# A change to a kernel

A Trainium2 kernel in Tile. Each change is traced through the code before it is run; then its result is given, and at the end why.

## The inputs

From the reference program:

~~~python
D_MODEL = 1024
BATCH = 1
SEQ = 512
DEPTH = 2
CHUNK = 64
N_META = 16
N_HEADS = 8
N_KV_HEADS = 2
HEAD_DIM = 128
KV_GROUP = N_HEADS // N_KV_HEADS
ATTN_WIDTH = N_HEADS * HEAD_DIM
IDX_HEADS = 8
IDX_DIM = 64
TOPK_MAX = 256
Q_BLOCK = 64
ROPE_THETA = 10000.0
RNN_WIDTH = D_MODEL
RNN_BLOCKS = 8
RNN_BLOCK_DIM = RNN_WIDTH // RNN_BLOCKS
RNN_CONV = 4
LRU_C = 8.0
CONV_WIDTH = D_MODEL
CONV_KERNEL = 31
D_FF = -(-8 * D_MODEL // (3 * 256)) * 256
N_BRANCH = 3
NORM_EPS = 1e-6
IN_SPLITS = (
    N_HEADS * HEAD_DIM,
    N_KV_HEADS * HEAD_DIM,
    N_KV_HEADS * HEAD_DIM,
    IDX_HEADS * IDX_DIM,
    IDX_DIM,
    IDX_HEADS,
    RNN_WIDTH,
    RNN_WIDTH,
    2 * CONV_WIDTH,
    N_BRANCH * D_MODEL,
)
IN_WIDTH = sum(IN_SPLITS)
DEPTH_2 = 1
GRID_W = 64
HEAD_DIM_2 = 64
ATTN_W = N_HEADS * HEAD_DIM_2
NA_WIN_H = 8
NA_WIN_W = 16
SSM_W = 512
SSM_GROUP = 16
SSM_GROUPS = SSM_W // SSM_GROUP
SSM_STATE = 64
N_DIR = 2
DT_MIN = 1e-3
DT_MAX = 1e-1
LAMBDA_RE_MAX = -1e-4
def setup_inputs(seed=0):
    out = dict(first_inputs(seed))
    for name, value in second_inputs(seed + 1).items():
        if name != "x":
            out[name + "_2"] = value
    return out
def setup_inputs(seed=0):
    import zlib
    import numpy as np
    out = dict(_drawn_inputs(seed))
    spreads = {}
    factors = {'mix_norm_g': 4.162,
     'q_norm_g': 8.0,
     'k_norm_g': 8.0,
     'rnn_ba': 8.0,
     'rnn_bx': 8.0,
     'conv_dw_b': 4.627,
     'conv_ln_g': 7.586,
     'conv_ln_b': 8.0,
     'ffn_norm_g': 4.947,
     'ffn1_norm_2': 4.015,
     'mix_norm_2': 6.203,
     'na_rpb_2': 64.0,
     'ssm_lam_re_2': 64.0,
     'ssm_lam_im_2': 38.976,
     'ssm_log_dt_2': 41.424,
     'ssm_b_re_2': 55.72,
     'ssm_b_im_2': 55.424,
     'ssm_c_re_2': 55.44,
     'ssm_c_im_2': 55.184,
     'ssm_glu_b_2': 200.0,
     'ffn2_norm_2': 15.692,
     'ple_norm_2': 200.0,
     'ple_w_gate_2': 29.28,
     'p_2': 7.408,
     'ple_w_proj_2': 7.397}
    for name, (base, spread) in spreads.items():
        noise = np.random.default_rng([zlib.crc32(name.encode()), seed]).standard_normal(out[name].shape)
        drawn = base * np.exp(spread * noise) if base else spread * noise
        out[name] = __import__('jax').numpy.asarray(drawn.astype(out[name].dtype))
    for name, factor in factors.items():
        out[name] = (out[name] * factor).astype(out[name].dtype)
    return out
~~~

## The kernel

This version passes the check below. Parts that the changes do not touch are left out, as marked.

~~~python
# ... lines 1 to 6 stand in the diff
from concourse import mybir
from concourse._compat import with_exitstack
import concourse._compat as _compat
def _warn_once_fixed(msg, *args, **kwargs):
    kwargs.pop("level", None)
_compat.warn_once_per_call_stack = _warn_once_fixed
# ... lines 13 to 22 left out
OP = mybir.AluOpType
PSUM = bass.MemoryType.PSUM
DRAM = bass.MemoryType.DRAM
D = 1024
KB = 8
S = 512
NM = 16
T1 = S + NM
# ... lines 31 to 33 left out
HD = 128
NH = 8
QTILES = [(0, 80, 80), (80, 128, 208), (208, 128, 336), (336, 128, 464), (464, 64, 528)]
KBLK = [(0, 128), (128, 128), (256, 128), (384, 128), (512, 16)]
IDX_SCALE = (8 ** -0.5) * (64 ** -0.5)
# ... lines 39 to 44 stand in the diff
    def tables(n, dim):
        inv = np.power(f(10000.0), -np.arange(0, dim, 2, dtype=f) / f(dim)).astype(f)
        ang = (np.arange(n, dtype=f)[:, None] * inv[None, :]).astype(f)
        return np.cos(ang).T.astype(f), np.sin(ang).T.astype(f)
    c, s = tables(T1, 128)
    ca = np.concatenate([c, c], 0)
    sa = np.concatenate([-s, s], 0)
    c, s = tables(T1, 64)
# ... lines 53 to 61 left out
    for ty, (c0, k0) in enumerate(((0, 0), (16, 8), (48, 32))):
# ... lines 63 to 77 left out
def segs(n):
    return [(0, 264), (264, 264)] if n == 528 else [(0, n)]
def v2(ap, n):
    return ap.rearrange("p (a t) -> p a t", a=2) if n == 528 else ap
class Net:
# ... lines 83 to 90 left out
        self.ps = P("ps", 1, space=PSUM)
# ... lines 92 to 94 left out
        self.pm = self.pmx.enter_context(tc.tile_pool(name="m1", bufs=1))
# ... lines 96 to 98 left out
    def tl(self, pool, shape, dt, tag, bufs):
        self.uid += 1
        return pool.tile(shape, dt, tag=tag, name=f"{tag}{self.uid}", bufs=bufs)
    TAGS1 = {"br": (T1, 16), "cv": (T1 + 30, 9), "L": (T1 + 3, 8), "S": (T1, 5), "r": (T1 + 3, 2)}
    TAGS2 = {"br": (S, 16), "X": (S, 16), "S": (S, 7)}
    def big(self, tag, dt=F32):
        if tag == "n":
            return self.tl(self.pn, [128, T1], dt, "n", 16)
        w, b = self.tags[tag]
        return self.tl(self.pm, [128, w], dt, tag, b)
    def mm(self):
        return self.tl(self.ps, [128, 2, 512], F32, "mm", 2)
    def pss(self):
        return self.tl(self.ps, [128, 512], F32, "s", 3)
# ... lines 113 to 123 left out
    def run_low(self, g, d):
        with self.low(d):
            for _ in g:
                pass
# ... lines 128 to 144 left out
        for key, ap, k0, kb, c0, w, perm in chunks:
# ... lines 146 to 148 left out
        self.raw = {}
        self.nload = self.nsplit = self.npc = 0
        self.ready = {}
    def _load(self):
        key, ap, k0, kb, c0, w, perm = self.chunks[self.nload]
        raw = self.tl(self.pw, [128, 8, 128], F32, "raw", RAW)
        src = ap[k0 * 128:(k0 + kb) * 128, c0:c0 + w].rearrange("(k p) c -> p k c", p=128)
        self.nc.sync.dma_start(raw[:, :kb, :w], src)
        self.raw[self.nload] = raw
        self.nload += 1
    def _split(self):
        nc = self.nc
        key, ci, kb, m0, w, perm = self.pieces[self.nsplit]
        while self.nload <= ci:
            self._load()
        raw = self.raw[ci]
        hi = self.tl(self.pw, [128, 8, 128], F32R, "whi", HI)
        lo = self.tl(self.pw, [128, 8, 128], F32R, "wlo", LO)
        if perm:
            for h in range(2):
                src = raw[:, :, m0 + 64 * h:m0 + 64 * h + 64].rearrange("p k (a d) -> p k a d", a=2)
                dst = lambda t: t.rearrange("p k (a h d) -> p k a h d", a=2, h=2)[:, :, :, h]
                nc.scalar.activation(dst(hi), src, AF.Copy)
                nc.vector.tensor_tensor(dst(lo), src, dst(hi).bitcast(F32), op=OP.subtract)
        else:
            src = raw[:, :kb, m0:m0 + w]
            nc.scalar.activation(hi[:, :kb, :w], src, AF.Copy)
            nc.vector.tensor_tensor(lo[:, :kb, :w], src, hi[:, :kb, :w].bitcast(F32), op=OP.subtract)
        self.ready[self.nsplit] = (hi, lo, kb, w)
        self.nsplit += 1
        while self.nload < min(len(self.chunks), ci + RAW):
            self._load()
    def piece(self, key):
        with self.hot(400 if self.npc else 0):
            while self.nsplit < min(self.npc + AHEAD, len(self.pieces)):
                self._split()
        assert self.pieces[self.npc][0] == key, (self.pieces[self.npc][0], key)
        r = self.ready.pop(self.npc)
# ... lines 187 to 205 stand in the diff
    def split(self, src, n, tag, scale=None):
        nc = self.nc
        th, tl = tag if isinstance(tag, tuple) else (tag, tag)
        hi, lo = self.big(th, F32R), self.big(tl, F32R)
        if scale is None:
            nc.scalar.activation(hi[:, :n], src, AF.Copy)
            nc.vector.tensor_tensor(lo[:, :n], src, hi[:, :n].bitcast(F32), op=OP.subtract)
        else:
            if isinstance(scale, float):
                nc.scalar.activation(hi[:, :n], src, AF.Copy, scale=scale)
            else:
                nc.scalar.activation(hi[:, :n], src, AF.Identity, scale=scale)
            nc.vector.scalar_tensor_tensor(lo[:, :n], src, scale, hi[:, :n].bitcast(F32),
                                           op0=OP.mult, op1=OP.subtract)
        return hi, lo
    def rsqrt(self, v, y, t):
        nc = self.nc
# ... lines 223 to 232 stand in the diff
        p = self.pss()
        for i in range(nb):
            w = min(128, n - 128 * i)
            nc.tensor.matmul(p[:w, i:i + 1], acc[:, 128 * i:128 * i + w], self.ones[:, 0:1],
                             start=True, stop=True)
        st = self.tl(self.pc, [128, 3, 8], F32, "tst", 2)
        v, y, t = st[:, 0, :nb], st[:, 1, :nb], st[:, 2, :nb]
        nf = n // 128
        if nf < nb:
            nc.vector.memset(v, 1.0)
            w = n - 128 * nf
            nc.vector.tensor_scalar(v[:w, nf:nb], p[:w, nf:nb], scale, EPS, op0=OP.mult, op1=OP.add)
        nc.vector.tensor_scalar(v[:, :nf], p[:, :nf], scale, EPS, op0=OP.mult, op1=OP.add)
        self.rsqrt(v, y, t)
        return y, st
    def bcast_row(self, y, n, out):
        nc = self.nc
        nb = -(-n // 128)
        for i0 in range(0, nb, 4):
            p = self.pss()
            c0, c1 = 128 * i0, min(n, 128 * (i0 + 4))
# ... lines 254 to 258 left out
    def second_pool(self):
        self.pmx.close()
        self.pmx = ExitStack()
        self.pm = self.pmx.enter_context(self.tc.tile_pool(name="m2", bufs=1, reuse_waits="tile"))
        self.tags = self.TAGS2
    def norm_new(self, n, gcol, tags, otag="n"):
        nm = type("Nm", (), {})()
        nm.n, nm.g, nm.tags, nm.otag = n, gcol, tags, otag
        nm.hg, nm.src = [], []
        nm.acc = None
        return nm
    def norm_feed(self, nm, h, hg=None):
# ... lines 271 to 274 left out
        if nm.acc is None:
            nm.acc = self.tl(self.pn, [128, T1], F32, "acc", 1)
            nc.scalar.activation(nm.acc[:, :n], h[:, :n], AF.Square)
        else:
            sq = self.big("S")
            nc.scalar.activation(sq[:, :n], h[:, :n], AF.Square)
            nc.vector.tensor_tensor(nm.acc[:, :n], nm.acc[:, :n], sq[:, :n], op=OP.add)
    def norm_stat(self, nm):
        nm.y, _ = self.token_stat(nm.acc, nm.n, 1.0 / D)
        nm.R = self.tl(self.pn, [128, T1], F32, "R", 1)
        nm.out = []
    def norm_rows(self, nm):
        self.bcast_row(nm.y, nm.n, nm.R)
    def norm_hooks(self, nm):
        return [lambda: self.norm_stat(nm), lambda: self.norm_rows(nm)]
# ... lines 290 to 296 stand in the diff
    def setup(self):
        nc, a, pc = self.nc, self.a, self.pc
        T = lambda shape, dt, name: pc.tile(shape, dt, tag=name, name=name, bufs=1)
        self.ident = T([128, 128], F32, "ident")
        nc.sync.dma_start(self.ident, a["c_ident"])
# ... lines 302 to 304 left out
        nc.vector.memset(self.omean, 1.0 / D)
    def load_x(self, nm):
        nc, a = self.nc, self.a
        xt = []
        for hf in range(2):
            for i in range(4):
                t = self.big("cv" if hf == 0 else "L")
# ... lines 312 to 314 left out
            if hf == 0:
                ms = [self.big("cv") for _ in range(2)]
# ... lines 317 to 322 stand in the diff
                                self.ident[:16, :16])
        for k in range(KB):
            p = self.pss()
            for i in range(4):
                nc.tensor.transpose(p[:, 128 * i:128 * i + 128], xt[4 * (k // 4) + i][:, 128 * (k % 4):128 * (k % 4) + 128],
# ... lines 328 to 334 stand in the diff
        nc = self.nc
        eng = eng or nc.gpsimd
        out = {}
        total = sum(ap.shape[0] * (ap.shape[1] // 128) for _, ap in rows)
        dst = self.pc.tile([128, total], F32, tag=name, name=name, bufs=1)
        flat = []
        c = 0
        for key, ap in rows:
            kb = ap.shape[1] // 128
            n = ap.shape[0] * kb
            out[key] = dst[:, c:c + n]
            flat.append((ap.rearrange("r (k p) -> (r k) p", p=128), n, c))
            c += n
        i0 = 0
        while i0 < total:
            w = min(128, total - i0)
            st = self.tl(self.pn, [128, 128], F32, "pstage", 1)
            for ap, n, c in flat:
                lo, hi = max(c, i0), min(c + n, i0 + w)
# ... lines 354 to 399 left out
    def rnn_rate(self, pr, pool):
        nc = self.nc
        lam = pr["rnn_lambda"]
        s = self.tl(pool, [128, 6, 8], F32, "rate", 1)
        y, e, z, z2, q, d = (s[:, i] for i in range(6))
        nc.vector.tensor_scalar(y, lam, -1.0, None, op0=OP.mult)
        nc.vector.tensor_tensor(d, lam, y, op=OP.min)
        self.exp_small(d, e, pool, 8)
        nc.vector.tensor_scalar(d, e, 2.0, None, op0=OP.add)
        nc.vector.reciprocal(d, d)
        nc.vector.tensor_tensor(z, e, d, op=OP.mult)
        nc.vector.tensor_tensor(z2, z, z, op=OP.mult)
        nc.vector.tensor_scalar(q, z2, 1.0 / 17, 1.0 / 15, op0=OP.mult, op1=OP.add)
        for i in (13, 11, 9, 7, 5, 3, 1):
            nc.vector.tensor_tensor(q, q, z2, op=OP.mult)
            nc.vector.tensor_scalar(q, q, 1.0 / i, None, op0=OP.add)
        nc.vector.tensor_tensor(q, q, z, op=OP.mult)
        nc.vector.tensor_scalar(y, y, 0.0, None, op0=OP.max)
        cq = self.pc.tile([128, 2, 8], F32, tag="cq", name=f"cq{self.l}", bufs=1)
        nc.vector.scalar_tensor_tensor(cq[:, 0], q, 2.0, y, op0=OP.mult, op1=OP.add)
        nc.vector.tensor_scalar(cq[:, 1], cq[:, 0], -4.0, None, op0=OP.mult)
        nc.vector.tensor_scalar(cq[:, 0], cq[:, 0], 2.0, None, op0=OP.mult)
        return cq
    def mix_chunks(self, l):
        w = self.a["w_in"][l]
        ch = []
        A = lambda key, c0, wd=256, perm=False: ch.append((key, w, 0, 8, c0, wd, perm))
        A("qi", 1536, 256, True)
        A("qi", 1792, 256, True)
        A("ki", 2048, 72)
        def cv(c):
            A("cvg", 4168 + 1024 + 256 * c)
            A("cva", 4168 + 256 * c)
        def branch(b, name, w):
            for c in range(0, 1024, 128 * w):
# ... lines 435 to 442 stand in the diff
        for c in range(4):
            if c == 0:
                cv(3)
            else:
                A("gt", 6216 + 256 * (c - 1))
                if c == 3:
                    A("gt", 6216 + 256 * 3)
            if c < 3:
                A("q", 256 * c + 256)
# ... lines 452 to 454 left out
        for k in (0, 0, 0, 0, 1, 1, 1, 0, 1, 0, 0, 0, 1, 1, 1, 1):
            j = done[k]
# ... lines 457 to 463 stand in the diff
    def mix(self, l):
        nc, a, pc = self.nc, self.a, self.pc
        self.l = l
        pr = self.pr
        n = T1
        off = 0 if l == 0 else NM
        no = n - off
        pm = self.pm
        L = lambda: self.big("L")
        SS = lambda: self.big("S")
        nm = self.nm
        half = self.cs["half"]
        tab = self.tl(pm, [128, 2, T1], F32, "tab", 1)
        nc.sync.dma_start(tab, a["c_rope"][:, 0:2])
        cvs = [self.big("cv") for _ in range(9)]
        ti = cvs[5:7]
        for j in range(2):
            nc.sync.dma_start(ti[j][:, :n], a["c_rope"][:, 2 + j])
# ... lines 482 to 494 stand in the diff
            nc.scalar.activation(q[64:128], p[0:64], AF.Copy)
# ... lines 496 to 508 stand in the diff
        kd, ks = SS(), SS()
        for q in range(4):
            nc.scalar.activation(kd[32 * q:32 * q + 32, :n], kw[32 * (q // 2):32 * (q // 2) + 32, :n], AF.Copy)
            nc.scalar.activation(ks[32 * q:32 * q + 32, :n], kw[32 * (1 - q // 2):32 * (1 - q // 2) + 32, :n], AF.Copy)
        nc.vector.tensor_tensor(kd[:, :n], kd[:, :n], ti[0][:, :n], op=OP.mult)
        nc.vector.tensor_tensor(ks[:, :n], ks[:, :n], ti[1][:, :n], op=OP.mult)
        nc.vector.tensor_tensor(kd[:, :n], kd[:, :n], ks[:, :n], op=OP.add)
# ... lines 516 to 521 stand in the diff
            q0, nq, _ = qt[i]
# ... lines 523 to 534 stand in the diff
        nc.vector.tensor_scalar(pr["conv_dw_w"], pr["conv_dw_w"], 0.5, None, op0=OP.mult)
        gs = pc.tile([128, 1], F32, tag="gs", name=f"gs{l}", bufs=1)
        nc.scalar.activation(gs[0:64], pr["q_norm_g"][64:128, :], AF.Copy)
        nc.scalar.activation(gs[64:128], pr["q_norm_g"][0:64, :], AF.Copy)
        masks = []
        m0 = self.tl(pm, [128, 80], BF, "mk0", 1)
# ... lines 541 to 546 left out
        def score(i):
            q0, nq, ln = qt[i]
            work = self.tl(pm, [128, ln], F32, f"work{i}", 1)
            works.append(work)
# ... lines 551 to 568 stand in the diff
            for pair in ((1, 2), (3, 4)):
                for i in pair:
                    nq, ln = qt[i][1:]
                    if nq == 128:
                        nc.vector.memset(works[i - 1][:64, ln - 64:ln], -1e38)
                for r in range(16):
                    ms = {}
                    for i in pair:
                        nq, work = qt[i][1], works[i - 1]
                        ms[i] = self.tl(pm, [128, 8], F32, "m8", 4)
                        nc.vector.max(out=ms[i][:nq], in_=work[:nq])
                    for i in pair:
                        nq, work = qt[i][1], works[i - 1]
                        nc.vector.match_replace(out=work[:nq], in_to_replace=ms[i][:nq], in_values=work[:nq],
                                                imm_value=-3e38)
                for i in pair:
                    nq, work = qt[i][1], works[i - 1]
# ... lines 586 to 592 stand in the diff
            y = cvs[j - 1]
            ys.append(y)
            f = nc.vector.tensor_scalar(y[:, :no], u[:, off + 30:off + 30 + no], w[:, 30 * 8 + j:30 * 8 + j + 1],
                                    pr["conv_dw_b"][:, j:j + 1], op0=OP.mult, op1=OP.add)
            if last[0] is not None:
                self.after(f, last[0])
            for t in range(30):
                last[0] = nc.vector.scalar_tensor_tensor(y[:, :no], u[:, off + t:off + t + no],
                                                         w[:, t * 8 + j:t * 8 + j + 1], y[:, :no], op0=OP.mult, op1=OP.add)
                yield 0.69
# ... lines 603 to 611 stand in the diff
                o = self.block("cva", xs, n)
                u = cvs[2 * c + e]
# ... lines 614 to 626 stand in the diff
            raw, sq, sw = L(), L(), L()
# ... lines 628 to 640 stand in the diff
                nc.scalar.activation(sw[0:64, :n], raw[64:128, :n], AF.Copy)
                nc.scalar.activation(sw[64:128, :n], raw[0:64, :n], AF.Copy)
                y, _ = self.token_stat(sq, n, 1.0 / HD)
                nc.vector.tensor_tensor(raw[:, :n], raw[:, :n], tab[:, 0], op=OP.mult)
                nc.vector.tensor_tensor(sw[:, :n], sw[:, :n], tab[:, 1], op=OP.mult)
                nc.vector.tensor_tensor(raw[:, :n], raw[:, :n], sw[:, :n], op=OP.add)
                kr[g] = (raw, y)
            yield
            for g in range(2):
                raw, y = kr[g]
                rk = L()
                self.bcast_row(y, n, rk)
                k = self.tl(pm, [128, T1], F32, "kk", 2)
# ... lines 654 to 658 left out
            for g in range(2):
                raw = vr[g]
# ... lines 661 to 667 left out
                nc.scalar.activation(vt[:16, 4, 128 * g:128 * g + 128], p[:16, :128], AF.Copy)
                yield
        fk = finish_keys()
        for c in (1, 2):
            for _ in conv_in(c):
                next(fk, None)
        merged = []
        def gates(c):
            for e in range(2):
                o = self.block("gt", xs, no, off)
                mg = self.tl(self.pn, [128, T1], F32, "h", 8)
                nc.scalar.activation(v2(mg[:, :no], no), self.pv(o, no), AF.Tanh, scale=0.5)
                merged.append(mg)
# ... lines 681 to 696 stand in the diff
        heads = {}
        def queries(c):
            qs, sqs = [], []
            for e in range(2):
                o = self.block("q", xs, no, off)
                sq = L()
                nc.scalar.activation(v2(sq[:, :no], no), self.pv(o, no), AF.Square)
                sw = L()
                q = L()
                rope(o, tab[:, 0], tab[:, 1], q, no, off, sw)
                qs.append(q)
                sqs.append(sq)
                if e == 0:
                    yield
            ps = self.pss()
# ... lines 712 to 726 left out
        def scores(it):
# ... lines 728 to 730 left out
            q0, nq, ln = qt[i]
# ... lines 732 to 734 left out
            if ln <= 512:
                pt = self.pss()
                nc.tensor.matmul(pt[:nq, :ln], qx, kk[g][:, :ln], start=True, stop=True)
                nc.vector.tensor_tensor_reduce(out=sc[:nq, :ln], in0=pt[:nq, :ln], in1=masks[i][:nq, :ln],
                                               scale=1.0, scalar=-3e38, op0=OP.add, op1=OP.max,
# ... lines 740 to 755 left out
        def turn(it):
            q0, nq, ln = qt[it["i"]]
            nb = -(-ln // 128)
            pp = self.pss()
            pT = self.big("r")
            sc = it["sc"]
            for b in range(nb):
                w = min(128, ln - 128 * b)
                nc.tensor.transpose(pp[:w, nq * b:nq * b + nq], sc[:nq, 128 * b:128 * b + w],
                                    self.ident[:nq, :nq])
            nf = ln // 128
            if nf:
                nc.scalar.activation(pT[:, :nq * nf], pp[:, :nq * nf], AF.Copy)
            if nf < nb:
                w = ln - 128 * nf
                nc.scalar.activation(pT[:w, nq * nf:nq * nf + nq], pp[:w, nq * nf:nq * nf + nq], AF.Copy)
            it["pT"] = pT
# ... lines 773 to 808 left out
        for _ in queries(0):
# ... lines 810 to 826 left out
        br = []
# ... lines 828 to 844 left out
        def rnn_gates(j):
            u, wab = uu[j]
            th = []
            for g in range(2):
                t = SS()
                for s0, sn in segs(n):
                    p = self.pss()
                    nc.tensor.matmul(p[:, :sn], wab[:, g], u[:, s0:s0 + sn], start=True, stop=True)
                    nc.scalar.activation(t[:, s0:s0 + sn], p[:, :sn], AF.Tanh, bias=hb[:, g, j:j + 1],
                                         scale=0.5)
                th.append(t)
            t2, q, er, v = L(), th[0], th[1], u
            nc.scalar.activation(t2[:, :n], th[0][:, :n], AF.Tanh, bias=cq[:, 0, j:j + 1], scale=cq[:, 0, j:j + 1])
            ex = nc.scalar.activation(q[:, :n], th[0][:, :n], AF.Exp, bias=cq[:, 1, j:j + 1],
                                      scale=cq[:, 1, j:j + 1])
            nc.vector.scalar_tensor_tensor(v[:, :n], th[1][:, :n], 1.0, u[:, :n], op0=OP.add, op1=OP.mult)
            nc.vector.tensor_scalar(q[:, :n], q[:, :n], 0.5, 0.5, op0=OP.mult, op1=OP.add)
            nc.vector.scalar_tensor_tensor(er[:, :n], t2[:, :n], 1.0, q[:, :n], op0=OP.add, op1=OP.mult)
# ... lines 863 to 870 stand in the diff
            ge = nc.scalar.activation(v2(g[:, :no], no), self.pv(o, no), AF.Gelu_apprx_tanh)
            return g, ge
        def gated(g, h):
            h = h[:, off:n]
            nc.vector.tensor_tensor(h, h, g[:, :no], op=OP.mult)
            hi, lo = self.big("br", F32R), self.big("br", F32R)
            cp = nc.scalar.activation(hi[:, :no], h, AF.Copy)
            nc.vector.tensor_tensor(lo[:, :no], h, hi.bitcast(F32)[:, :no], op=OP.subtract)
            br.append((hi, lo))
            return cp
        for c in range(2):
            st, gl = [], []
            if c == 0:
                rnn_in(0)
                rnn_in(1)
# ... lines 886 to 895 stand in the diff
            for g in gl:
                self.after(g[1], prev)
                prev = g[1]
            for t2, v, q in st:
# ... lines 900 to 905 stand in the diff
            for e in range(2, 4):
                gl.append(gate_in())
# ... lines 908 to 913 left out
        def conv_norm():
            acc = self.tl(self.pn, [128, T1], F32, "acc", 1)
            nc.vector.tensor_tensor(acc[:, :no], ys[0][:, :no], ys[1][:, :no], op=OP.add)
            for j in range(2, 8):
                nc.vector.tensor_tensor(acc[:, :no], acc[:, :no], ys[j][:, :no], op=OP.add)
# ... lines 919 to 924 left out
            acc = self.tl(self.pn, [128, T1], F32, "acc", 1)
            for j in range(8):
# ... lines 927 to 929 left out
                else:
                    sq = self.big("r")
                    nc.scalar.activation(sq[:, :no], ys[j][:, :no], AF.Square)
                    nc.vector.tensor_tensor(acc[:, :no], acc[:, :no], sq[:, :no], op=OP.add)
            yield
            y, _ = self.token_stat(acc, no, 1.0 / D)
            Rc = L()
            self.bcast_row(y, no, Rc)
            yield
            for j in range(8):
                t, th = ys[j], self.big("r")
                nc.vector.tensor_tensor(t[:, :no], t[:, :no], Rc[:, :no], op=OP.mult)
                nc.scalar.activation(t[:, :no], t[:, :no], AF.Identity, bias=pr["conv_ln_b"][:, j:j + 1],
                                     scale=pr["conv_ln_g"][:, j:j + 1])
# ... lines 944 to 959 stand in the diff
        return mb, hd, off, no
    def wout(self, mb, hd, off, no, nm):
        nc = self.nc
        for k in range(KB):
            hr = self.big("S")
            nc.gpsimd.dma_start(hr[:, :no], hd[k][:, off:off + no])
            o = self.block("wout", mb, no)
            h = self.tl(self.pn, [128, T1], F32, "h", 8)
            nc.vector.tensor_tensor(v2(h[:, :no], no), self.pv(o, no), v2(hr[:, :no], no), op=OP.add)
# ... lines 969 to 995 left out
    def ffn(self, nm, n, res, done, atag, bg=None):
# ... lines 997 to 999 left out
        def up(c, xs, raw):
            sl = []
            if raw:
                first = [self.block("g", xs, n, hook=f) for f in self.norm_hooks(nm)]
                R = nm.R
# ... lines 1005 to 1039 left out
        for _ in range(KB):
# ... lines 1041 to 1115 left out
        nm = self.norm_new(n, self.p2["ffn2_norm_2"], ["X"] * 8, "br")
# ... lines 1117 to 1135 left out
        A = lambda key, c0: ch.append((key, w, 0, 8, c0, 256, False))
# ... lines 1137 to 1159 left out
    def cmul(self, ore, oim, ar, ai, br, bi, t, neg=False):
# ... lines 1161 to 1163 left out
        tt(ore, ar, br, op=OP.mult)
        tt(ore, ore, t, op=OP.subtract)
        tt(t, ai, br, op=OP.mult)
# ... lines 1167 to 1172 left out
        nc, a, pm = self.nc, self.a, self.pm
# ... lines 1174 to 1178 left out
        (lre, lim, ldt, dt, A, th, em, r, s, c, sn, cs, x, y, den, cr, ci, r8, er, ei) = (sp[:, i] for i in range(20))
# ... lines 1180 to 1191 left out
        tt(A, lre, dt, op=OP.mult)
        tt(th, lim, dt, op=OP.mult)
        yield 4.0
        nc.scalar.activation(s, A, AF.Tanh, scale=0.5)
# ... lines 1196 to 1208 left out
        ts(th, th, 0.5, None, op0=OP.mult)
        ts(x, th, -1.0, None, op0=OP.mult)
        tt(x, th, x, op=OP.max)
# ... lines 1212 to 1214 left out
        tt(sn, s, c, op=OP.mult)
        ts(sn, sn, 2.0, None, op0=OP.mult)
# ... lines 1217 to 1222 left out
        tt(y, r, sn, op=OP.mult)
        tt(den, lre, lre, op=OP.mult)
        tt(A, lim, lim, op=OP.mult)
        tt(den, den, A, op=OP.add)
        nc.vector.reciprocal(den, den)
        tt(cr, x, lre, op=OP.mult)
        tt(A, y, lim, op=OP.mult)
        tt(cr, cr, A, op=OP.add)
        tt(cr, cr, den, op=OP.mult)
        tt(ci, y, lre, op=OP.mult)
        tt(A, x, lim, op=OP.mult)
        tt(ci, ci, A, op=OP.subtract)
# ... lines 1235 to 1256 left out
        src, dst = (cs, sn), (er, ei)
# ... lines 1258 to 1372 left out
        nc, pm = self.nc, self.pm
        tt = nc.vector.tensor_tensor
        SS = lambda: self.big("S")
        sw = []
# ... lines 1377 to 1466 left out
        nc, a, pm = self.nc, self.a, self.pm
        n = S
        SS = lambda: self.big("S")
# ... lines 1470 to 1472 left out
        first = [self.block("s", nm.hg, n, hook=f) for f in self.norm_hooks(nm)]
        R = nm.R
# ... lines 1475 to 1482 left out
        xs = nm.out
# ... lines 1484 to 1490 left out
        q, k, vt = [], [], []
# ... lines 1492 to 1508 left out
        merged, gate = [], []
# ... lines 1510 to 1568 left out
        def turn(it):
            pp = self.pss()
            for j in range(2):
                nc.tensor.transpose(pp[:, 128 * j:128 * j + 128], it["sc"][:, 128 * j:128 * j + 128], self.ident)
            pT = slot[3 + it["x"] % 2]
            nc.scalar.activation(pT, pp[:, :256], AF.Copy)
            it["pT"] = pT
# ... lines 1576 to 1594 left out
        for _ in project(0):
# ... lines 1596 to 1619 left out
        for _ in gs:
# ... lines 1621 to 1652 left out
        for key, ap, kb in (("pp", a["ple_w_proj_2"][0], 2), ("pg", a["ple_w_gate_2"][0], 8)):
# ... lines 1654 to 1656 left out
    def ple_in(self):
        nc, a, pm = self.nc, self.a, self.pm
# ... lines 1659 to 1663 left out
        for k in range(2):
# ... lines 1665 to 1667 left out
            hi, lo = pt[:, k, 0], pt[:, k, 1]
# ... lines 1669 to 1672 left out
    def ple(self, nm, out):
        nc, a, pm = self.nc, self.a, self.pm
        n = S
        SS = lambda: self.big("S")
        pj = []
# ... lines 1678 to 1686 left out
        R = nm.R
        h = nm.src
        acc = self.tl(self.pn, [128, T1], F32, "acc", 1)
        fin = [self.tl(pm, [128, 2, D], F32, "sw", 2) for _ in range(2)]
        def gate(k):
            o = self.block("pg", nm.hg if k < 3 else nm.out, n)
            t = SS()[:, :n]
            if k < 3:
                nc.vector.tensor_tensor(t, self.pv(o, n), R[:, :n], op=OP.mult)
                nc.scalar.activation(t, t, AF.Tanh, scale=0.5)
# ... lines 1697 to 1741 stand in the diff
        'ffn1_w_gate_2', 'ffn1_w_up_2', 'ffn1_w_down_2', 'mix_norm_2', 'w_in_2', 'na_rpb_2', 'ssm_lam_re_2',
        'ssm_lam_im_2', 'ssm_log_dt_2', 'ssm_b_re_2', 'ssm_b_im_2', 'ssm_c_re_2', 'ssm_c_im_2', 'ssm_d_2',
        'ssm_glu_w_2', 'ssm_glu_b_2', 'w_attn_out_2', 'w_ssm_out_2', 'w_out_2', 'ffn2_norm_2', 'ffn2_w_gate_2',
        'ffn2_w_up_2', 'ffn2_w_down_2', 'ple_norm_2', 'ple_w_gate_2', 'ple_w_proj_2', 'final_norm_2']
# ... lines 1746 to 1750 left out
def kernel(**inputs):
    import concourse.bacc as _bacc
    from concourse.bass_utils import run_bass_kernel_spmd as _run
# ... lines 1754 to 1767 left out
~~~

## The check

Each version is built for the chip and then run in the instruction-level simulator with its race detector on. The run must end, and the outputs must be finite and agree with the reference within bounds. A version can fail by a data race, a semaphore race, a deadlock, NaN or inf, wrong values, a read of memory that it has not written, or a refusal by the build. The simulator fills memory that was never written with NaN and refuses most reads of bytes that still belong to an earlier tile. Tile gives a tile its slot at its first write; tiles of one tag take their slots in the order in which the code first writes them, while other ready work may be reordered; a deadlock over slots is found when the kernel is built.

## Change 1, to the kernel above

~~~diff
--- before.py
+++ after.py
@@ -1,6 +1,7 @@
 import math
 from collections import deque
 from contextlib import ExitStack
+from itertools import chain
 import numpy as np
 import concourse.bass as bass
 import concourse.tile as tile
@@ -39,6 +40,8 @@
 NEG = -1e30
 CONVLOW = 4000
 HOOK = 4
+DEFER = 2
+TAIL = 2
 RAW, HI, LO, AHEAD = 2, 4, 4, 2
 def const_arrays():
     f = np.float32
@@ -187,19 +190,27 @@
         self.npc += 1
         return r
     def block(self, key, xs, n, off=0, out=None, first=True, last=True, hook=None):
-        nc = self.nc
         hi, lo, kb, w = self.piece(key)
         o = out if out is not None else self.mm()
-        for k in range(kb):
+        self.product(o, hi, lo, kb, w, xs, segs(n), off, first, last, hook)
+        return o
+    def product(self, o, hi, lo, kb, w, xs, sg, off=0, first=True, last=True, hook=None, ks=None):
+        for k in ks or range(kb):
             xh, xl = xs[k]
             if hook is not None and k == HOOK:
                 hook()
             for j, (wt, x) in enumerate(((lo, xh), (hi, xl), (hi, xh))):
-                for b, (s0, sn) in enumerate(segs(n)):
-                    nc.tensor.matmul(o[:w, b, :sn], wt[:, k, :w], x[:, off + s0:off + s0 + sn],
-                                     start=first and k == 0 and j == 0,
-                                     stop=last and k == kb - 1 and j == 2)
-        return o
+                for b, (s0, sn) in enumerate(sg):
+                    self.nc.tensor.matmul(o[:w, b, :sn], wt[:, k, :w], x[:, off + s0:off + s0 + sn],
+                                          start=first and k == 0 and j == 0,
+                                          stop=last and k == kb - 1 and j == 2)
+    def block_pair(self, key, xs, n):
+        ps = [self.piece(key) for _ in range(2)]
+        os = [self.mm() for _ in range(2)]
+        for k in range(KB):
+            for (hi, lo, kb, w), o in zip(ps, os):
+                self.product(o, hi, lo, kb, w, xs, segs(n), ks=[k])
+        return os
     @staticmethod
     def pv(o, n, r0=0, r1=128):
         return o[r0:r1, :, :264] if n == 528 else o[r0:r1, 0, :n]
@@ -223,10 +234,9 @@
         nc.vector.tensor_scalar(y.bitcast(I32), v.bitcast(I32), -0.5, float(0x5f3759df),
                                 op0=OP.mult, op1=OP.add)
         for _ in range(3):
-            nc.vector.tensor_tensor(t, y, y, op=OP.mult)
+            nc.vector.scalar_tensor_tensor(t, y, -0.5, y, op0=OP.mult, op1=OP.mult)
             nc.vector.tensor_tensor(t, t, v, op=OP.mult)
-            nc.vector.tensor_scalar(t, t, -0.5, 1.5, op0=OP.mult, op1=OP.add)
-            nc.vector.tensor_tensor(y, y, t, op=OP.mult)
+            nc.vector.scalar_tensor_tensor(y, t, 1.5, y, op0=OP.add, op1=OP.mult)
     def token_stat(self, acc, n, scale):
         nc = self.nc
         nb = -(-n // 128)
@@ -290,7 +300,7 @@
     def norm_apply(self, nm):
         nc, n = self.nc, nm.n
         k = len(nm.out)
-        t = self.big("S")
+        t = self.big("r" if "r" in self.tags else "S")
         nc.vector.scalar_tensor_tensor(t[:, :n], nm.src[k][:, :n], nm.g[:, k:k + 1], nm.R[:, :n],
                                        op0=OP.mult, op1=OP.mult)
         nm.out.append(self.split(t[:, :n], n, nm.otag))
@@ -317,6 +327,8 @@
                 for j in range(2):
                     nc.scalar.dma_start(ms[j][:16, :512], a["meta"][:, 512 * j:512 * j + 512])
         self.h = []
+        self._split()
+        self._split()
         pm = self.pss()
         for k in range(KB):
             nc.tensor.transpose(pm[:, 16 * k:16 * k + 16], ms[k // 4][:16, 128 * (k % 4):128 * (k % 4) + 128],
@@ -328,7 +340,10 @@
                                     self.ident)
             h = self.tl(self.pn, [128, T1], F32, "h", 8)
             nc.vector.tensor_copy(h[:, :16], pm[:, 16 * k:16 * k + 16])
-            nc.scalar.activation(h[:, 16:T1], p, AF.Copy)
+            if k % 2:
+                nc.vector.tensor_copy(h[:, 16:T1], p)
+            else:
+                nc.scalar.activation(h[:, 16:T1], p, AF.Copy)
             self.h.append(h)
             self.norm_feed(nm, h)
     def params(self, rows, name, eng=None):
@@ -435,8 +450,8 @@
                 A("gt", 6216 + 1024 * b + c, 128 * w)
                 ch.append(("o", self.a[name][l], 0, 8, c, 128 * w, False))
         cv(0)
+        A("v", 1280)
         A("k", 1024)
-        A("v", 1280)
         cv(1)
         cv(2)
         A("q", 0)
@@ -457,7 +472,7 @@
             A("yg" if k else "xr", (3144 if k else 2120) + 128 * j, 128)
             done[k] += 1
         branch(1, "w_o_rnn", 2)
-        branch(2, "w_o_conv", 4)
+        branch(2, "w_o_conv", 8)
         for c in range(4):
             ch.append(("wout", self.a["w_out"][l], 0, 8, 256 * c, 256, False))
         return ch
@@ -482,13 +497,19 @@
         hd = self.tl(self.pd, [KB, 128, T1], F32, "hsp", 1)
         for k in range(KB):
             nc.gpsimd.dma_start(hd[k], nm.src[k][:, :n])
-        first = [self.block("qi", nm.hg, no, off, hook=f) for f in self.norm_hooks(nm)]
+        first = []
+        if l == 0:
+            for o in self.block_pair("qi", nm.hg, n):
+                t = L()
+                nc.scalar.activation(v2(t[:, :n], n), self.pv(o, n), AF.Copy)
+                first.append(v2(t[:, :n], n))
+        first += [self.pv(self.block("qi", nm.hg, no, off, hook=f), no) for f in self.norm_hooks(nm)]
         R = nm.R
         rt = cvs[7:9]
         for j in range(2):
             nc.vector.tensor_tensor(rt[j][:, :n], ti[j][:, :n], R[:, :n], op=OP.mult)
-        def rope(o, C, Sg, dst, m=n, s0=0, sw=None):
-            p = self.pv(o, m)
+        def rope(o, C, Sg, dst, m=n, s0=0, sw=None, flat=False):
+            p = o if flat else self.pv(o, m)
             sw = SS() if sw is None else sw
             q = v2(sw[:, :m], m)
             nc.scalar.activation(q[0:64], p[64:128], AF.Copy)
@@ -496,13 +517,14 @@
             nc.vector.tensor_tensor(v2(dst[:, :m], m), p, v2(C[:, s0:s0 + m], m), op=OP.mult)
             nc.vector.tensor_tensor(sw[:, :m], sw[:, :m], Sg[:, s0:s0 + m], op=OP.mult)
             nc.vector.tensor_tensor(dst[:, :m], dst[:, :m], sw[:, :m], op=OP.add)
-        qi = []
-        for b in range(4):
-            o = first[b] if b < 2 else self.block("qi", nm.hg, no, off)
-            t = L()
-            rope(o, rt[0], rt[1], t, no, off)
-            qi.append(t)
-            self.norm_apply(nm)
+        qi = {}
+        def turn_q(b):
+            if b >= len(first):
+                first.append(self.pv(self.block("qi", nm.hg, no, off), no))
+            qi[b] = L()
+            rope(first[b], rt[0], rt[1], qi[b], no, off, flat=True)
+        for b in ((2, 3) if l == 0 else (0, 1, 2, 3)):
+            turn_q(b)
         o = self.block("ki", nm.hg, n)
         kw = SS()
         nc.vector.tensor_tensor(v2(kw[:72, :n], n), self.pv(o, n, 0, 72), v2(R[:72, :n], n), op=OP.mult)
@@ -516,6 +538,9 @@
         ki = [L(), L()]
         for j in range(2):
             nc.vector.tensor_scalar(ki[j][:, :n], kd[:, :n], half[:, j:j + 1], None, op0=OP.mult)
+        if l == 0:
+            turn_q(0)
+            turn_q(1)
         qt = QTILES if l == 0 else [(16, 64, 80)] + QTILES[1:]
         wi = self.tl(pm, [128, 5, 8], F32, "wi", 1)
         for i in range(1, 5):
@@ -523,12 +548,9 @@
             p = self.pss()
             nc.tensor.transpose(p[:nq, :72], kw[:72, q0:q0 + nq], self.ident[:72, :72])
             nc.scalar.activation(wi[:nq, i], p[:nq, 64:72], AF.Copy, scale=IDX_SCALE)
-        self.norm_apply(nm)
-        self.norm_apply(nm)
         while len(nm.out) < KB:
             self.norm_apply(nm)
         xs = nm.out
-        cq = self.rnn_rate(pr, pm)
         hb = pc.tile([128, 2, 8], F32, tag="hb", name=f"hb{l}", bufs=1)
         nc.vector.tensor_scalar(hb[:, 0], pr["rnn_ba"], 0.5, None, op0=OP.mult)
         nc.vector.tensor_scalar(hb[:, 1], pr["rnn_bx"], 0.5, None, op0=OP.mult)
@@ -551,18 +573,16 @@
             step = 512 if ln <= 512 else 264
             for h in range(8):
                 wcol = wi[:nq, i, h:h + 1]
-                r = self.big("r") if h else None
+                r = self.big("r")
                 for s0 in range(0, ln, step):
                     w = min(step, ln - s0)
                     p = self.pss()
                     nc.tensor.matmul(p[:nq, :w], qi[h // 2][:, q0 - off:q0 - off + nq], ki[h % 2][:, s0:s0 + w],
                                      start=True, stop=True)
-                    if h == 0:
-                        nc.vector.tensor_scalar(work[:nq, s0:s0 + w], p[:nq, :w], 0.0, wcol,
-                                                op0=OP.max, op1=OP.mult)
-                    else:
-                        nc.scalar.activation(r[:nq, s0:s0 + w], p[:nq, :w], AF.Relu)
-                if h:
+                    nc.scalar.activation(r[:nq, s0:s0 + w], p[:nq, :w], AF.Relu)
+                if h == 0:
+                    nc.scalar.activation(work[:nq], r[:nq, :ln], AF.Copy, scale=wcol)
+                else:
                     nc.vector.scalar_tensor_tensor(work[:nq], r[:nq, :ln], wcol, work[:nq],
                                                    op0=OP.mult, op1=OP.add)
         def topk():
@@ -586,7 +606,7 @@
                     nc.vector.tensor_scalar(work[:nq], work[:nq], -2e38, NEG, op0=OP.is_ge, op1=OP.mult)
                     masks.append(work)
                 yield
-        ys = []
+        ys, later = [], []
         last = [None]
         def conv(j, u):
             w = pr["conv_dw_w"]
@@ -603,9 +623,13 @@
         def conv_in(c):
             th = []
             for e in range(2):
-                o = self.block("cvg", xs, n)
+                o = self.block("cvg", xs if c else nm.hg, n)
                 t = SS()
-                nc.scalar.activation(v2(t[:, :n], n), self.pv(o, n), AF.Tanh, scale=0.5)
+                if c:
+                    nc.scalar.activation(v2(t[:, :n], n), self.pv(o, n), AF.Tanh, scale=0.5)
+                else:
+                    nc.vector.tensor_tensor(v2(t[:, :n], n), self.pv(o, n), v2(R[:, :n], n), op=OP.mult)
+                    nc.scalar.activation(t[:, :n], t[:, :n], AF.Tanh, scale=0.5)
                 th.append(t)
                 yield
             for e in range(2):
@@ -614,13 +638,28 @@
                 nc.vector.memset(u[:, :30], 0.0)
                 nc.vector.scalar_tensor_tensor(v2(u[:, 30:30 + n], n), v2(th[e][:, :n], n), 1.0,
                                                self.pv(o, n), op0=OP.add, op1=OP.mult)
-                self.run_low(conv(2 * c + e, u), CONVLOW)
+                if 2 * c + e < KB - DEFER:
+                    self.run_low(conv(2 * c + e, u), CONVLOW)
+                else:
+                    later.append(conv(2 * c + e, u))
                 yield
-        cin = conv_in(0)
+        vt = self.tl(pm, [128, 5, 256], F32, "vt", 1)
+        vr = []
+        def values_in():
+            for g in range(2):
+                o = self.block("v", xs, n)
+                raw = SS()
+                nc.scalar.activation(v2(raw[:, :n], n), self.pv(o, n), AF.Copy)
+                vr.append(raw)
+                yield
+        cin = chain(conv_in(0), values_in())
+        next(cin)
+        next(cin)
         for i in range(1, 5):
             score(i)
-            next(cin)
+            next(cin, None)
         self.run_low(topk(), 700)
+        cq = self.rnn_rate(pr, pm)
         kk, kr = [], []
         for g in range(2):
             o = self.block("k", xs, n)
@@ -628,13 +667,6 @@
             nc.scalar.activation(v2(raw[:, :n], n), self.pv(o, n), AF.Identity, scale=pr["k_norm_g"])
             nc.scalar.activation(v2(sq[:, :n], n), self.pv(o, n), AF.Square)
             kr.append((raw, sq, sw))
-        vt = self.tl(pm, [128, 5, 256], F32, "vt", 1)
-        vr = []
-        for g in range(2):
-            o = self.block("v", xs, n)
-            raw = SS()
-            nc.scalar.activation(v2(raw[:, :n], n), self.pv(o, n), AF.Copy)
-            vr.append(raw)
         def finish_keys():
             for g in range(2):
                 raw, sq, sw = kr[g]
@@ -681,16 +713,16 @@
                 yield
         def branch(xb, w, between):
             for c in range(8 // w):
-                between(c)
                 th = []
                 for e in range(w):
+                    between(w * c + e)
                     o = self.block("gt", xs, no, off)
-                    t = SS()
+                    t = L() if e < w - 4 else SS()
                     nc.scalar.activation(v2(t[:, :no], no), self.pv(o, no), AF.Tanh, scale=0.5)
                     th.append(t)
                 for e in range(w):
                     m = merged[w * c + e]
-                    o = self.block("o", xb, no)
+                    o = self.block("o", xb(), no)
                     tv = v2(th[e][:, :no], no)
                     nc.vector.scalar_tensor_tensor(tv, tv, 1.0, self.pv(o, no), op0=OP.add, op1=OP.mult)
                     nc.vector.tensor_tensor(m[:, :no], m[:, :no], th[e][:, :no], op=OP.add)
@@ -863,8 +895,8 @@
             nc.vector.tensor_scalar(er[:, :n], er[:, :n], -1.0, 2.0, op0=OP.mult, op1=OP.add)
             nc.vector.tensor_tensor(q[:, :n], q[:, :n], er[:, :n], op=OP.mult)
             nc.vector.tensor_tensor(v[:, :n], v[:, :n], q[:, :n], op=OP.mult)
-            nc.vector.tensor_scalar(q[:, :n], q[:, :n], 2.0, -1.0, op0=OP.mult, op1=OP.add)
-            return (t2, v, q), ex
+            vm = nc.vector.tensor_scalar(q[:, :n], q[:, :n], 2.0, -1.0, op0=OP.mult, op1=OP.add)
+            return (t2, v, q), (ex, vm)
         def gate_in():
             o = self.block("yg", xs, no, off)
             g = self.big("br")
@@ -886,10 +918,10 @@
             for e in range(3):
                 if e < 2:
                     rnn_in(4 * c + e + 2)
-                s3, ex = rnn_gates(4 * c + e)
+                s3, (ex, vm) = rnn_gates(4 * c + e)
                 st.append(s3)
             gl.append(gate_in())
-            s3, ex = rnn_gates(4 * c + 3)
+            s3, (ex, vm) = rnn_gates(4 * c + 3)
             st.append(s3)
             gl.append(gate_in())
             prev = ex
@@ -900,6 +932,10 @@
                 sq = nc.scalar.activation(t2[:, :n], t2[:, :n], AF.Sqrt)
                 self.after(sq, prev)
                 prev = sq
+            if c:
+                last[0] = vm
+                for g in later:
+                    self.run_low(g, CONVLOW)
             for t2, v, q in st:
                 nc.vector.tensor_tensor(v[:, :n], v[:, :n], t2[:, :n], op=OP.mult)
                 nc.vector.tensor_tensor_scan(t2[:, :n], q[:, :n], v[:, :n], 0.0, op0=OP.mult, op1=OP.add)
@@ -944,16 +980,19 @@
                 nc.scalar.activation(th[:, :no], t[:, :no], AF.Tanh, scale=0.5)
                 nc.vector.scalar_tensor_tensor(t[:, :no], th[:, :no], 1.0, t[:, :no], op0=OP.add, op1=OP.mult)
         cn = conv_norm()
-        def between(c):
-            pg = next(self.pgen, None)
-            self.pnext = pg or self.pnext
-            if cn is not None and c:
+        def between(i, steps):
+            if i % 4 == 0:
+                self.pnext = next(self.pgen, None) or self.pnext
+            if i in steps:
                 next(cn)
-        branch(br, 2, between)
-        self.run_low(cn, 30)
-        cb = [self.split(t[:, :no], no, "br", scale=0.5) for t in ys]
-        cn = None
-        branch(cb, 4, between)
+        cb = []
+        def conv_out():
+            if not cb:
+                self.run_low(cn, 30)
+                cb.extend(self.split(t[:, :no], no, "br", scale=0.5) for t in ys)
+            return cb
+        branch(lambda: br, 2, lambda i: between(i, (6,)))
+        branch(conv_out, 8, lambda i: between(i, (0, 3)))
         for self.pnext in self.pgen:
             pass
         mb = [self.split(m[:, :no], no, "br", scale=0.5) for m in merged]
@@ -1697,45 +1736,63 @@
             else:
                 nc.scalar.activation(t, self.pv(o, n), AF.Tanh, scale=0.5)
             return t
-        def add(k, t):
-            hk = h[k][:, :n]
-            nc.vector.scalar_tensor_tensor(t, t, 1.0, pj[k][:, :n], op0=OP.add, op1=OP.mult)
+        def add(k, t, c0=0, w=S):
+            hk = h[k][:, c0:c0 + w]
+            av = acc[:, c0:c0 + w]
+            nc.vector.scalar_tensor_tensor(t, t, 1.0, pj[k][:, c0:c0 + w], op0=OP.add, op1=OP.mult)
             nc.vector.tensor_tensor(hk, hk, t, op=OP.add)
-            self.fin_block(k, hk, acc, fin)
-        th = []
-        for k in range(3):
-            th.append(gate(k))
-            for _ in range(3 if k < 2 else 2):
-                self.norm_apply(nm)
+            if k == 0:
+                nc.scalar.activation(av, hk, AF.Square)
+            else:
+                sq = SS()[:, :w]
+                nc.scalar.activation(sq, hk, AF.Square)
+                nc.vector.tensor_tensor(av, av, sq, op=OP.add)
+            g = SS()[:, :w]
+            nc.vector.tensor_scalar(g, hk, self.p2["final_norm_2"][:, k:k + 1], None, op0=OP.mult)
+            late.append((k, g, c0, w))
+        late = []
+        def turn():
+            k, g, c0, w = late.pop(0)
+            p = self.pss()
+            for i in range(w // 128):
+                nc.tensor.transpose(p[:, 128 * i:128 * i + 128], g[:, 128 * i:128 * i + 128], self.ident)
+            for q in range(w // 256):
+                nc.scalar.activation(fin[c0 // 256 + q][:, :, 128 * k:128 * k + 128],
+                                     p[:, 256 * q:256 * q + 256].rearrange("p (i d) -> p i d", i=2), AF.Copy)
+        for _ in range(KB):
+            self.norm_apply(nm)
+        th = [gate(k) for k in range(3)]
         for k in range(3):
             add(k, th[k])
-        for k in range(3, KB):
-            add(k, gate(k))
-        y, _ = self.token_stat(acc, n, 1.0 / D)
-        for i in range(4):
-            f = fin[i // 2][:, i % 2]
-            if i % 2:
-                nc.scalar.activation(f, f, AF.Copy, scale=y[:, i:i + 1])
-            else:
-                nc.vector.tensor_scalar(f, f, y[:, i:i + 1], None, op0=OP.mult)
-            nc.sync.dma_start(out[0, 128 * i:128 * i + 128, :], f)
-    def fin_block(self, k, hk, acc, fin):
-        nc = self.nc
-        n = S
-        if k == 0:
-            nc.scalar.activation(acc[:, :n], hk, AF.Square)
-        else:
-            sq = self.big("S")
-            nc.scalar.activation(sq[:, :n], hk, AF.Square)
-            nc.vector.tensor_tensor(acc[:, :n], acc[:, :n], sq[:, :n], op=OP.add)
-        g = self.big("S")
-        nc.vector.tensor_scalar(g[:, :n], hk, self.p2["final_norm_2"][:, k:k + 1], None, op0=OP.mult)
-        p = self.pss()
-        for i in range(4):
-            nc.tensor.transpose(p[:, 128 * i:128 * i + 128], g[:, 128 * i:128 * i + 128], self.ident)
+        for k in range(3, KB - TAIL):
+            t = gate(k)
+            for _ in range(3 if k == 3 else 1):
+                turn()
+            add(k, t)
+        ws = [self.piece("pg") for _ in range(TAIL)]
+        def leave(q):
+            y, _ = self.token_stat(acc[:, 256 * q:256 * q + 256], 256, 1.0 / D)
+            for i in range(2):
+                f = fin[q][:, i]
+                if i:
+                    nc.scalar.activation(f, f, AF.Copy, scale=y[:, i:i + 1])
+                else:
+                    nc.vector.tensor_scalar(f, f, y[:, i:i + 1], None, op0=OP.mult)
+                r = 256 * q + 128 * i
+                nc.sync.dma_start(out[0, r:r + 128, :], f)
         for q in range(2):
-            nc.scalar.activation(fin[q][:, :, 128 * k:128 * k + 128],
-                                 p[:, 256 * q:256 * q + 256].rearrange("p (i d) -> p i d", i=2), AF.Copy)
+            for k in range(KB - TAIL, KB):
+                hi, lo, kb, w = ws[k - KB + TAIL]
+                o = self.mm()
+                self.product(o, hi, lo, kb, w, nm.out, [(0, 256)], 256 * q)
+                t = SS()[:, :256]
+                nc.scalar.activation(t, o[:, 0, :256], AF.Tanh, scale=0.5)
+                turn()
+                if q and k == KB - TAIL:
+                    leave(0)
+                add(k, t, 256 * q, 256)
+        turn()
+        leave(1)
 _INS = ['x', 'meta', 'mix_norm_g', 'w_in', 'q_norm_g', 'k_norm_g', 'rnn_conv_w', 'rnn_conv_b', 'rnn_wa', 'rnn_ba',
         'rnn_wx', 'rnn_bx', 'rnn_lambda', 'conv_dw_w', 'conv_dw_b', 'conv_ln_g', 'conv_ln_b', 'w_o_attn', 'w_o_rnn',
         'w_o_conv', 'w_out', 'ffn_norm_g', 'w_ffn_gate', 'w_ffn_up', 'w_ffn_down', 'p_2', 'ffn1_norm_2',
~~~

### Trace

1. The hunks, in order.
- Import `chain`; constants `DEFER`, `TAIL`.
- `block` becomes `piece` plus `product`; new `block_pair` (two "mm" tiles).
- `rsqrt`: fewer VectorE operations.
- `norm_apply`: temporary in tag "r" where that tag exists.
- `load_x`: two early `_split` calls; `h` copies alternate engines.
- `mix_chunks`: "v" before "k"; conv branch width 8.
- `mix`: `block_pair` and two "L" copies in layer 0; `turn_q`; `xs` built in one go; `rnn_rate` moved.
- `score`: head 0 goes through "r" and ScalarE.
- `conv_in`: c = 0 gate from `nm.hg` and `R`; last two convs deferred; values run inside `cin`.
- `branch`: per-e `between`, callable `xb`, "L" or "S" temporaries. `rnn_gates` also returns `vm`.
- `ple`: new `add`, `turn`, `leave`, and halved tail blocks.

2. `product` and `block_pair`. Does `start` still fall once per group? With `ks=[0]`, `ks or range(kb)` gives [0], and `k == 0 and j == 0` sets start on each segment. Trips k = 1..6 set none; k = 7, j = 2 sets stop. The two groups alternate, and the Trainium skill (PSUM) says a first matmul clears bits over its 2 KiB bank, so two open groups in one bank would break. Each `mm()` is [128, 2, 512] fp32, two whole banks, and the segments of 264 use one bank each. Four separate banks, and "mm" has 2 slots, so both tiles fit.

3. Weight pieces. `load_x` splits pieces 0 and 1, both from "qi". `piece` at npc = 0 wants nsplit 2 and adds nothing; at npc = 1 it splits piece 2. HI = LO = 4 covers three live. Whether the chunk list is set before `load_x` stands in left-out lines; the printed lines do not contradict it.

4. `rsqrt`: t = -0.5·y·y, then ·v, then y = (t+1.5)·y. This equals the old y·(1.5 - 0.5·v·y²).

5. Layer 0 index queries. `first` = [t0, t1, pv2, pv3], since `norm_hooks` has two entries. Pieces 0 and 1 go to the pair, 2 and 3 to the hooked blocks, so heads match. The copies hold unnormalised rows, and `rope` multiplies by `rt` = `ti`·R, so normalisation enters as for the PSUM blocks. Views: n = 528 gives [128, 2, 264] on both sides of the copies into `first` and of the product with `C`; for layer 1, no = 512 gives flat 2-D views.

"L" first writes: t0, t1, qi2, qi3, ki0, ki1, qi0, qi1, which is 8 for 8 slots, so no slot has to be reclaimed within this run. "S": two rope temporaries, then `kw`, `kd`, `ks`; the later two `turn_q` temporaries take slots freed by the first ropes or by `kd`, `ks`. `kw` remains for the `wi` transposes. No wait here points at a later instruction.

6. `norm_apply` with "r": two slots, each temporary consumed by its own `split`. `xs` is complete before any `cin` step, and `nm.out` is created by the hook before the first apply.

7. `score`. `nc.scalar.activation(work[:nq], r[:nq, :ln], AF.Copy, scale=wcol)`: is an AP scale with Copy accepted? The earlier version's last stage used `AF.Copy, scale=y[:, i:i + 1]`, and the skill gives ACTIVATE per-partition scale operands. `r` is written over 0..ln by both steps (264 twice for 528), so no unwritten column is read. relu(p)·w equals the old max-then-multiply.

8. `cin`. `conv_in(0)` yields after cvg0, cvg1, cva0, cva1, then `values_in` after v0, v1: six. Two plus four `next` calls consume exactly these. Chunk order cv(0), v, k agrees with blocks cvg, cvg, cva, cva, v, v, k. The c = 0 gate forms hg·W·R then tanh of half, the same quantity as xs·W. Are `nm.hg` and `R` still alive? No printed "R" write falls between; the hg tag is chosen in left-out lines, and no "br" write is printed before these blocks. "S" live: th0, th1, then vr0, vr1; both `vr` were also held across `conv_in(1)` before.

9. Deferred convs. 2c+e of 6 and 7 go to `later`. conv(6) reads `cvs[6]`, writes `cvs[5]`; conv(7) reads `cvs[7]`, writes `cvs[6]`. They run in that order, and conv(5), which read `cvs[5]`, was emitted earlier, so Tile orders that reuse. `ys` still grows 0..7, since append is inside the generator. `last[0] = vm` ties conv(6) to an earlier VectorE instruction, so the edge points backwards in the program and cannot by itself make a cycle. `conv_norm` starts only after the c loop.

10. Branch of width 8. Chunks give eight "gt" then eight "o", as the code takes them; raw tiles are 128 wide and widths of 256 and 512 already passed, so chunks must be cut in the left-out lines. Temporaries: e < 4 in "L" (4), the rest in "S" (4 of 5). `next(cn)` runs at i = 6, then 0 and 3: three calls, as before at c = 1, 2, 3. The third call takes `Rc` from "L", five of 8. `conv_out` then finishes `cn` with "r" temporaries and fills sixteen "br" tiles; the old "br" readers all sit in the preceding branch. `xb()` is evaluated before `piece`, so piece order stands. For w = 2, `e < -2` is never true, so "S" is used.

11. `ple`. All eight `norm_apply` calls precede `gate(0..2)`, which read `nm.hg`. Could outputs and hg share slots? Their tags stand in left-out lines; before, six applies already preceded the last hg reader in the code and that version passed, so separate tags are likely.

"S" has 7: th0..2, g0, sq1, g1 reach 6 as th0 ends; sq2, g2 reuse ended slots. At k = 3 live are g0, g1, g2, t3; three `turn` calls clear the g's. Later one g waits at a time. No cycle.

Tail: q0k6 turns g5; q0k7 turns (6, 0); q1k6 turns (7, 0), then `leave(0)`: `fin[0]` has all eight column blocks. q1k7 turns (6, 256); the last `turn` does (7, 256), then `leave(1)`. `turn` for w = 256 makes two transposes and one copy into `fin[c0 // 256]`. `token_stat` on 256 columns gives nb = nf = 2, so y columns 0 and 1 are written and used. `acc` halves are complete: k = 7 adds its half before each stat. `off` = 256q with segment (0, 256) reads columns 256..511 at most.

12. Weighing. No printed line gives a race, missing write or slot cycle. The riskiest access is the late read of `nm.hg` and `R` in `conv_in(0)` together with the full "L" tag in layer 0; the eight-for-eight count and the absence of an intervening printed reuse close these as far as lines show. Remaining doubt lies in left-out tags and the early `_split`. The forecast is a pass.

Verdict before the run: it passes the check (chance of passing: 80 in 100).

### Result

The version passed the check.

## Why change 1 passed

A near version read memory that it had not written, or went out of bounds:

~~~text
RuntimeError: Attempt to read data for sbuf tensor sw4826_31136 (id: 3740) accessed memory that's potentially conflicting with
  - sw4369_28571 (line 104, id: 3357)
~~~

From that version to this one:

~~~diff
--- before.py
+++ after.py
@@ -1771,18 +1771,6 @@
             add(k, t)
         ws = [self.piece("pg") for _ in range(TAIL)]
-        for q in range(2):
-            c0 = 256 * q
-            for k in range(KB - TAIL, KB):
-                hi, lo, kb, w = ws[k - KB + TAIL]
-                o = self.mm()
-                self.product(o, hi, lo, kb, w, nm.out, [(0, 256)], c0)
-                t = SS()[:, :256]
-                nc.scalar.activation(t, o[:, 0, :256], AF.Tanh, scale=0.5)
-                if late:
-                    turn()
-                add(k, t, c0, 256)
-            if q:
-                turn()
-            y, _ = self.token_stat(acc[:, c0:c0 + 256], 256, 1.0 / D)
+        def leave(q):
+            y, _ = self.token_stat(acc[:, 256 * q:256 * q + 256], 256, 1.0 / D)
             for i in range(2):
                 f = fin[q][:, i]
@@ -1793,4 +1781,17 @@
                 r = 256 * q + 128 * i
                 nc.sync.dma_start(out[0, r:r + 128, :], f)
+        for q in range(2):
+            for k in range(KB - TAIL, KB):
+                hi, lo, kb, w = ws[k - KB + TAIL]
+                o = self.mm()
+                self.product(o, hi, lo, kb, w, nm.out, [(0, 256)], 256 * q)
+                t = SS()[:, :256]
+                nc.scalar.activation(t, o[:, 0, :256], AF.Tanh, scale=0.5)
+                turn()
+                if q and k == KB - TAIL:
+                    leave(0)
+                add(k, t, 256 * q, 256)
+        turn()
+        leave(1)
 _INS = ['x', 'meta', 'mix_norm_g', 'w_in', 'q_norm_g', 'k_norm_g', 'rnn_conv_w', 'rnn_conv_b', 'rnn_wa', 'rnn_ba',
         'rnn_wx', 'rnn_bx', 'rnn_lambda', 'conv_dw_w', 'conv_dw_b', 'conv_ln_g', 'conv_ln_b', 'w_o_attn', 'w_o_rnn',
~~~

The place where the near version broke is the tail of `ple`. The scaling of `f = fin[q][:, i]` reads all eight 128-column blocks, and before it only `turn()` writes them, in the tail one add late.

With `TAIL = 2`, the turn at q = 0, k = 6 places block 5 and the turn at k = 7 places (6, 0). So (7, 0) is still in `late` when the q = 0 trips end. The next `turn()`, at q = 1, k = 6, pops it, and `if q and k == KB - TAIL:` calls `leave(0)` only after that. The closing `turn()` places (7, 256) before `leave(1)`.

The near version ran its stat and scaling at the end of each q trip and turned first only under `if q:`. For q = 0, columns 896 to 1023 of `fin[0]` were therefore unwritten when scaled. `fin` has tag "sw"; the message reports a read of `sw4826_31136` meeting bytes of the earlier `sw4369_28571`. The message does not name the line of the read, but the two versions differ only in this tail, whose only "sw" tiles are `fin`; at q = 1 the near version turns (7, 0), (6, 256) and (7, 256) before it scales `fin[1]`, so only `fin[0]` lacks a block. The rule, from the stated check, is that the simulator refuses most reads of bytes still belonging to an earlier tile.

The `acc` halves were complete in both versions: the k = 7 add precedes the stat.

The trace in hindsight. The forecast was right. Step 11 decided it: "q1k6 turns (7, 0), then `leave(0)`: `fin[0]` has all eight column blocks", the very order that the near version lacked. Step 12 ranked `conv_in(0)` and the full "L" tag as riskiest, while the near run failed at the tail of `ple`. Steps 3, 8, 10 and 11 rested partly on left-out lines: the chunk list before the early `_split`, the hg tags, the chunk cutting and first yield of `conv_norm`, and the output tags in `ple`. The pass settles these for the simulator; a chip was not run."}

To carry over. When a loop's writes are deferred through a queue and its result now leaves in parts, pop the queue by hand and check that each part's last write is emitted before the read of that whole part.
